# A change to a kernel

A Trainium2 kernel in Tile. Each change is traced through the code before it is run; then its result is given, and at the end why.

## The inputs

From the reference program:

~~~python
D_MODEL = 1024
BATCH = 1
SEQ = 512
DEPTH = 1
EPS = 1e-6
A_GROUPS = 8
A_GROUP_DIM = D_MODEL // A_GROUPS
A_WIDTH = A_GROUPS * A_GROUP_DIM
CHUNK = 128
B_HEADS = 8
B_HEAD_DIM = D_MODEL // 16
B_V_DIM = 2 * B_HEAD_DIM
QK_WIDTH = B_HEADS * 2 * B_HEAD_DIM
B_WIDTH = B_HEADS * B_V_DIM
Q_BLOCK = 128
IN_COLS = 2 * A_WIDTH + 2 * QK_WIDTH + B_WIDTH
N_GROUPS = 4
EXPERTS_PER_GROUP = 8
N_EXPERTS = N_GROUPS * EXPERTS_PER_GROUP
TOP_K = 2
D_EXPERT = D_MODEL // 4
MOE_BLOCK = 128
CHUNK_2 = 64
SB_BLOCK = 128
DN_HEADS = 4
DN_DK = 128
DN_DV = 128
DN_CONV = 4
SB_HEADS = 8
SB_DH = 64
DN_WIDTH = DN_HEADS * DN_DV
SB_WIDTH = SB_HEADS * SB_DH
N_BRANCH = 2
A_QKV1 = 2 * DN_HEADS * DN_DK + DN_WIDTH
A_Z1 = A_QKV1 + DN_WIDTH
A_B1 = A_Z1 + DN_HEADS
A_A1 = A_B1 + DN_HEADS
B_QKV1 = A_A1 + 3 * SB_WIDTH
B_Z1 = B_QKV1 + SB_WIDTH
G1 = B_Z1 + N_BRANCH * D_MODEL
PROJ_WIDTH = G1
_drawn_inputs = setup_inputs
def setup_inputs(seed=0):
    out = dict(first_inputs(seed))
    for name, value in second_inputs(seed + 1).items():
        if name != "x":
            out[name + "_2"] = value
    return out
def setup_inputs(seed=0):
    import zlib
    import numpy as np
    out = dict(_drawn_inputs(seed))
    spreads = {}
    factors = {'v_norm_g': 3.841,
     'b_s': 3.051,
     'q_norm_g': 4.395,
     'k_norm_g': 2.943,
     'lambda_k1': 5.281,
     'lambda_q2': 5.657,
     'sub_norm_g': 4.047,
     'b_gate': 3.865,
     'b_rg': 6.009,
     'b_re': 4.889,
     'norm_gain_2': 5.877,
     'b_gate_2': 8.0,
     'dn_out_gain_2': 8.0,
     'sb_q_gain_2': 8.0,
     'sb_k_gain_2': 8.0}
    for name, (base, spread) in spreads.items():
        noise = np.random.default_rng([zlib.crc32(name.encode()), seed]).standard_normal(out[name].shape)
        drawn = base * np.exp(spread * noise) if base else spread * noise
        out[name] = __import__('jax').numpy.asarray(drawn.astype(out[name].dtype))
    for name, factor in factors.items():
        out[name] = (out[name] * factor).astype(out[name].dtype)
    return out
~~~

## The kernel

This version passes the check below. Parts that the changes do not touch are left out, as marked.

~~~python
import math
from contextlib import ExitStack, contextmanager, nullcontext
import concourse.bass as bass
import concourse.tile as tile
from concourse import mybir
from concourse._compat import with_exitstack
from concourse.masks import make_identity
F = mybir.dt.float32
R = mybir.dt.float32r
I32 = mybir.dt.int32
BF = mybir.dt.bfloat16
AF = mybir.ActivationFunctionType
OP = mybir.AluOpType
AX = mybir.AxisListType
PSUM = bass.MemoryType.PSUM
P = 128
# ... lines 17 to 23 left out
    K.tc.cur_priority = value
    yield
    K.tc.cur_priority = old
def rsqrt_newton(K, out, src, scale, n, tag):
# ... lines 28 to 31 left out
    eng.tensor_scalar(v, src, scale, EPS, op0=OP.mult, op1=OP.add)
    ti = t.bitcast(I32)
    eng.tensor_scalar(ti, v.bitcast(I32), 1, None, op0=OP.logical_shift_right)
    eng.tensor_scalar(y.bitcast(I32), ti, -1.0, float(0x5F3759DF), op0=OP.mult, op1=OP.add)
    for it in range(3):
        eng.scalar_tensor_tensor(t, y, -0.5, y, op0=OP.mult, op1=OP.mult)
        eng.tensor_mul(t, t, v)
        last = eng.scalar_tensor_tensor(out if it == 2 else y, t, 1.5, y, op0=OP.add, op1=OP.mult)
    return last
def split_scaled(K, H, L, src, gain):
    K.nc.scalar.activation(H, src, AF.Copy, scale=gain)
    return K.nc.vector.scalar_tensor_tensor(L, src, gain, H.bitcast(F), op0=OP.mult, op1=OP.subtract)
def split_plain(K, H, L, src, eng=None):
    with K.tc.issue_after(K.h_after.ins) if K.h_after is not None else nullcontext():
        K.last_h = K.nc.scalar.copy(H, src)
    return (eng or K.nc.vector).tensor_sub(L, src, H.bitcast(F))
def load_w(K, W, n0, width, nk, name, hook=None):
    parts = []
    for q in range(0, nk, 4):
        raw = K.wp.tile([P, 4, width], F, name=f"raw_{name}_{q}", tag="raw", bufs=K.nraw)
        with K.tc.issue_after(K.load_after.ins) if K.load_after is not None else nullcontext():
            K.nc.sync.dma_start(raw, W[q * P:(q + 4) * P, n0:n0 + width].rearrange("(c p) n -> p c n", p=P))
        parts.append(raw)
        if q == 0 and hook is not None:
            hook()
    return parts
def dense(K, xs, W, n0, nk, evac, name, stationary="x", width=512, hook=None):
# ... lines 59 to 93 left out
def row_rms(K, src, out, name, both=False):
    nc = K.nc
    ss = K.sm.tile([P, 4, 2], F, name=f"ss_{name}", tag="ss")
    for t in range(4):
        for half in range(2):
            junk = K.sp.tile([P, 512], F, name=f"junk_{name}_{half}_{t}", tag=("junk", "jo")[half if both else 0],
                             bufs=(2, 1)[half if both else 0])
            if both and half:
                nc.vector.tensor_tensor_reduce(out=junk, in0=src[half][:, t], in1=src[half][:, t], op0=OP.mult, op1=OP.add,
# ... lines 103 to 108 left out
def const_cols(K, I, name, entries, dma):
    nc = K.nc
    rows = K.cp.tile([P, P], F, name=f"crows_{name}", tag="crows")
    cols = K.cp.tile([P, P], F, name=f"ccols_{name}")
# ... lines 113 to 118 left out
        K.c_off[key] = (cols, off)
# ... lines 120 to 123 left out
def consts_early(K, I):
    K.ident = K.cp.tile([P, P], F, name="ident")
    make_identity(K.nc, K.ident)
    K.c_off = {}
# ... lines 128 to 130 left out
    K.cc = colf
    const_cols(K, I, "a", [("g1", I["norm1_g"][0].rearrange("(c p) -> c p", p=P))], K.nc.scalar)
def consts(K, I):
# ... lines 134 to 136 left out
    const_cols(K, I, "b", [
        ("gq", I["q_norm_g"]), ("gk", I["k_norm_g"]), ("gsub", I["sub_norm_g"]), ("gv", I["v_norm_g"][0]),
        ("bg", seg("b_gate")), ("g2", seg("norm2_g")), ("g3", seg("norm_gain_2")), ("bg2", seg("b_gate_2")),
        ("gdn", I["dn_out_gain_2"]), ("cw", I["conv_w_2"][0].rearrange("k (c p) -> (k c) p", p=P)),
# ... lines 141 to 144 left out
def alibi(K):
# ... lines 146 to 148 left out
    base = K.cp.tile([P, 512], F, name="alibi")
# ... lines 150 to 153 left out
def neg_lambda(K, I):
    nc = K.nc
    lamv = K.sp.tile([P, 4, 64], F, name="lamv", tag="junk", bufs=2)
    for j, nm in enumerate(("lambda_q1", "lambda_k1", "lambda_q2", "lambda_k2")):
# ... lines 158 to 161 left out
    nc.vector.tensor_reduce(ls, lp, axis=AX.X, op=OP.add)
    nc.scalar.activation(ls, ls, AF.Exp)
    K.alog = K.cp.tile([P, 2, 4], F, name="alog")
    for j, nm in enumerate(("a_log_2", "dt_bias_2")):
        nc.sync.dma_start(K.alog[:, j], I[nm].to_broadcast((P, 4)))
    nc.scalar.activation(K.alog[:, 0], K.alog[:, 0], AF.Exp)
    nlam = K.sm.tile([P, 1], F, name="nlam")
    nc.vector.scalar_tensor_tensor(nlam, ls[:, 1:2], -0.2, ls[:, 0:1], op0=OP.add, op1=OP.subtract)
    return nlam
def first_attention(K, I, hs, filler):
# ... lines 172 to 174 left out
    def load_half(hh):
        tok = {}
        ssq = {}
        for nm, n0 in (("q", 2048), ("k", 3072)):
            T = K.t8.tile([P, 4, 512], F, name=f"{nm}tok{hh}", tag="t8")
            ss = K.sm.tile([P, 4, 8], F, name=f"ss{nm}{hh}")
            def ev(t, acc, T=T, ss=ss, nm=nm):
# ... lines 182 to 184 left out
                nc.vector.tensor_reduce(ss[:, t], junk.rearrange("p (g d) -> p g d", d=64), axis=AX.X, op=OP.add)
# ... lines 186 to 192 left out
            for t in range(4):
                v = T[:, t].rearrange("p (g d) -> p g d", d=64)
                nc.vector.tensor_mul(v, v, r[:, 8 * t:8 * t + 8].unsqueeze(2).to_broadcast((P, 8, 64)))
            tok[nm] = T
        V = K.t8.tile([P, 4, 512], F, name=f"vtok{hh}", tag="t8")
# ... lines 198 to 204 left out
    def scores(hh, j, Q, Kt):
# ... lines 206 to 208 left out
        for i, (src, g) in enumerate(((Q, "gq"), (Kt, "gk"))):
# ... lines 210 to 219 left out
        for b in range(4):
# ... lines 221 to 223 left out
            for i, (u, w) in enumerate(((0, 2), (0, 3), (1, 2))):
# ... lines 225 to 227 left out
            for c in range(2):
                nc.vector.tensor_tensor_reduce(
                    out=s[:, c, offs[b]:offs[b] + Ln], in0=pss[c][:, :Ln], in1=bias[:, 512 - Ln:],
                    op0=OP.add, op1=OP.max, scale=1.0, scalar=-3.0e38, accum_out=mx[:, b, c:c + 1])
        nc.vector.tensor_scalar_mul(mx, mx, -1.0)
        for b in range(4):
            for c in range(2):
                sl = s[:, c, offs[b]:offs[b] + P * (b + 1)]
                nc.scalar.activation(sl, sl, AF.Exp, bias=mx[:, b, c:c + 1], accum_out=sums[:, c, b:b + 1])
        rec = K.sm.tile([P, 2, 4], F, name=f"rec{h}", tag="rec", bufs=2)
        nc.vector.reciprocal(rec, sums)
# ... lines 239 to 241 left out
    def mix(st, V, O):
        h, cs, s, rec, coef, offs = st
        pso = K.psb.tile([P, 4, P], F, name=f"pso{h}", tag="ob", bufs=1)
        for b in range(4):
            sl = slice(offs[b], offs[b] + P * (b + 1))
            nc.vector.scalar_tensor_tensor(s[:, 0, sl], s[:, 1, sl], coef[:, b:b + 1], s[:, 0, sl],
                                           op0=OP.mult, op1=OP.add)
# ... lines 249 to 258 left out
        nc.vector.tensor_mul(O[:, :, cs], pso, rec[:, 0].unsqueeze(2).to_broadcast((P, 4, P)))
    def finish(hh, O):
        ss = K.sm.tile([P, 4, 4], F, name=f"sso{hh}")
        for t in range(4):
            junk = K.sp.tile([P, 512], F, name=f"jo{hh}{t}", tag="jo", bufs=1)
            nc.scalar.activation(junk, O[:, t], AF.Square)
            nc.vector.tensor_reduce(ss[:, t], junk.rearrange("p (g d) -> p g d", d=P), axis=AX.X, op=OP.add)
        r = K.sm.tile([P, 16], F, name=f"ro{hh}")
        rsqrt_newton(K, r, ss.rearrange("p a b -> p (a b)"), 1.0 / P, 16, f"o{hh}")
        for t in range(4):
            v = O[:, t].rearrange("p (g d) -> p g d", d=P)
            nc.vector.tensor_mul(v, v, r[:, 4 * t:4 * t + 4].unsqueeze(2).to_broadcast((P, 4, P)))
# ... lines 271 to 295 left out
        K.tc.cur_priority = p0 + 20000
        tok = nxt
    return halves, nxt
def gate_values(K, I, hs):
    nc = K.nc
    Vs = []
    for n in range(2):
        V = K.t8.tile([P, 4, 512], F, name=f"va{n}", tag="t8")
        ss = K.sm.tile([P, 4, 4], F, name=f"ssva{n}")
        def ev(t, acc):
# ... lines 306 to 308 left out
            nc.vector.tensor_reduce(ss[:, t], junk.rearrange("p (g d) -> p g d", d=P), axis=AX.X, op=OP.add)
# ... lines 310 to 317 left out
def gating(K, I, hs, Vs):
# ... lines 319 to 331 left out
    for n in range(2):
        z = K.sp.tile([P, 4, 512], F, name=f"z{n}", tag="s", bufs=2)
        for gg in range(4):
# ... lines 335 to 338 left out
            nc.vector.scalar_tensor_tensor(
                z[:, gg].rearrange("p (t s) -> p t s", s=P), ps, K.cc("gv", g),
                wb[:, 1, g:g + 1].to_broadcast((P, 4, P)), op0=OP.mult, op1=OP.add)
# ... lines 342 to 349 left out
def gate_unit(K, hs, Wg, g0, bkey, n, br, pool, tag):
    nc = K.nc
    g = pool.tile([P, 4, 512], F, name=f"g_{bkey}{br}{n}", tag=tag)
    def evg(t, acc):
        with after(K):
            nc.scalar.activation(g[:, t], acc, AF.Tanh, bias=K.cc(bkey, 8 * br + 4 * n + t), scale=0.5)
        nc.vector.tensor_scalar(g[:, t], g[:, t], 0.5, 0.5, op0=OP.mult, op1=OP.add)
# ... lines 357 to 378 left out
def first_block(K, I, dbg):
# ... lines 380 to 388 left out
    K.alibi = alibi(K)
# ... lines 390 to 393 left out
        h.append((K.t8.tile([P, 4, 512], R, name=f"hH{half}", tag="t8"),
                  K.t8.tile([P, 4, 512], R, name=f"hL{half}", tag="t8")))
# ... lines 396 to 402 left out
    for n in range(2):
        m = K.sp.tile([P, 4, 512], F, name=f"m1{n}", tag="s", bufs=2)
        for br, (ys, Wu) in enumerate(((ya, "w_up_a"), (yb, "w_up_b"))):
# ... lines 406 to 410 left out
def out_and_logits(K, I, m, xr):
    nc = K.nc
    wr = K.cp.tile([P, 8, 36], F, name="wr")
    K.br = K.cp.tile([P, 36], F, name="br")
    with K.tc.issue_after(K.sq_last.ins) if m is not None else nullcontext():
# ... lines 416 to 421 left out
    K.g2b = gg[:, 0]
    nc.scalar.dma_start(K.g2b, I["norm2_g"].to_broadcast((P, 1024)))
    G2 = K.t8r.tile([P, 2, 1024], F, name="G2", tag="t8r")
    K.Gs = [G2[:, 0], G2[:, 1], gg[:, 1]]
    for G in K.Gs:
        nc.gpsimd.memset(G, 0.0)
    K.h2d = K.dp.tile([512, 1024], F, name="x1d")
    K.ss2 = K.sm.tile([P, 4, 2], F, name="ss_n2")
    K.pre = {}
    def prefetch(e):
        K.pre[e] = moe_weights(K, I, e)
    x1, K.lgh = [], []
    for n in range(2):
# ... lines 435 to 467 left out
        for t in range(4):
            if n:
                with K.tc.issue_after(rdone.ins):
# ... lines 471 to 473 left out
        K.lgh = lgh
        for q in range(0, 4, 2):
            xg = K.sp.tile([P, 2, 512], F, name=f"x1g{n}{q}", tag="aT", bufs=2)
            nc.gpsimd.tensor_mul(xg, xo[:, q:q + 2], K.g2b[:, 512 * n:512 * n + 512].unsqueeze(1).to_broadcast((P, 2, 512)))
            nc.sync.dma_start(K.h2d.rearrange("(t p) d -> p t d", p=P)[:, q:q + 2, 512 * n:512 * n + 512], xg)
        x1.append(xo)
    return x1
def router_consts(K):
    nc, V = K.nc, K.nc.vector
# ... lines 483 to 486 left out
    K.slot = K.cp.tile([P, P], F, name="slot")
    V.tensor_copy(K.slot, it[:, 0])
    K.pj = K.cp.tile([P, 9], F, name="pj")
    V.tensor_copy(K.pj, it[:, 1, 0:9])
    pf = K.pj[:, 0:1]
    K.mh = K.cp.tile([P, 2], F, name="mh")
    V.tensor_scalar(K.mh[:, 0:1], pf, 64.0, None, op0=OP.is_lt)
    V.tensor_scalar(K.mh[:, 1:2], pf, 64.0, None, op0=OP.is_ge)
    K.Cb = K.cp.tile([P, 4, 16, 11], BF, name="Cb")
    V.tensor_copy(K.Cb[:, :, :, 0], pf.unsqueeze(2).to_broadcast((P, 4, 16)))
    for t in range(4):
        V.memset(K.Cb[:, t, :, 1], float(t - 32))
    K.ustr = K.cp.tile([P, 2, P], BF, name="ustr")
    V.tensor_sub(K.ustr[:, 0], K.uinc, K.ident)
    V.tensor_copy(K.ustr[:, 1], K.ones)
    K.JJ = K.cp.tile([P, 64], F, name="JJ")
    V.tensor_add(K.JJ, K.ident[:, 0:64], K.ident[:, 64:128])
def router(K):
# ... lines 505 to 508 left out
    def tmp(*shape):
        nonlocal off
        n = 1
        for v in shape:
            n *= v
        a = scr[:, off:off + n]
        off += n
        if len(shape) == 2:
            a = a.rearrange("p (a b) -> p a b", b=shape[1])
        elif len(shape) == 3:
            a = a.rearrange("p (a b c) -> p a b c", b=shape[1], c=shape[2])
        return a
    V = nc.vector
    def bc(a, shape):
        return a.to_broadcast((P,) + shape)
    lg = tmp(4, 36)
    V.tensor_mul(lg, K.lgh, bc(r2.unsqueeze(2), (4, 36)))
    V.tensor_add(lg, lg, bc(K.br.unsqueeze(1), (4, 36)))
    jf = K.pj[:, 1:9]
    def first_max(src, n, mx, oh, fi):
        g = src.shape[2]
        V.tensor_reduce(mx, src, axis=AX.X, op=OP.max)
        V.tensor_tensor(oh, src, bc(mx.unsqueeze(3), (4, g, n)), op=OP.is_equal)
        V.tensor_mul(oh, oh, bc(jf[:, :n].unsqueeze(1).unsqueeze(1), (4, g, n)))
        V.tensor_reduce(fi, oh, axis=AX.X, op=OP.min)
        V.tensor_tensor(oh, oh, bc(fi.unsqueeze(3), (4, g, n)), op=OP.is_equal)
    le = lg[:, :, 4:36].rearrange("p t (g e) -> p t g e", e=8)
    lgg = lg[:, :, 0:4].unsqueeze(2)
    m1, oh1, m2, oh2 = tmp(4, 4), tmp(4, 4, 8), tmp(4, 4), tmp(4, 4, 8)
    gm, ohg = tmp(4, 1), tmp(4, 1, 4)
    first_max(le, 8, m1, oh1, tmp(4, 4))
    le2 = tmp(4, 4, 8)
    V.scalar_tensor_tensor(le2, oh1, NEG, le, op0=OP.mult, op1=OP.add)
    first_max(lgg, 4, gm, ohg, tmp(4, 1))
    first_max(le2, 8, m2, oh2, tmp(4, 4))
    og = ohg.rearrange("p t o g -> p t (o g)")
    E1, E2 = oh1, oh2
    V.tensor_mul(E1, E1, bc(og.unsqueeze(3), (4, 4, 8)))
    V.tensor_mul(E2, E2, bc(og.unsqueeze(3), (4, 4, 8)))
    M = K.sm.tile([P, 5, 32], BF, name="Mcount")
    Mv = M[:, 0:4].rearrange("p t e -> p (t e)")
    E1f, E2f = (a.rearrange("p t g e -> p (t g e)") for a in (E1, E2))
    V.tensor_add(Mv, E1f, E2f)
    pre = K.sm.tile([P, 5, 32], BF, name="precount")
    V.memset(pre[:, 0], 0.0)
    for t in range(4):
        V.tensor_add(pre[:, t + 1], pre[:, t], M[:, t])
    psp = K.psb.tile([P, 5, 32], F, name="pspos", tag="b", bufs=3)
    nc.tensor.matmul(psp[:, 0:4], K.ustr[:, 0], M[:, 0:4], start=True, stop=False)
    nc.tensor.matmul(psp[:, 0:4], K.ustr[:, 1], pre[:, 0:4], start=False, stop=True)
    nc.tensor.matmul(psp[:, 4], K.ustr[:, 1], pre[:, 4], start=True, stop=True)
    K.posm = K.cp.tile([P, 4, 32], F, name="posm")
    big = tmp(4, 32)
    V.tensor_scalar(big.rearrange("p t e -> p (t e)"), Mv, -1.0e6, 1.0e6, op0=OP.mult, op1=OP.add)
    V.tensor_add(K.posm, big, psp[:, 0:4])
    def parts(src, out, n, eng):
        for i in range(3):
            eng.tensor_copy(out(i), src if n is None else bc(src.unsqueeze(2), (4, n)))
            if i < 2:
                eng.tensor_sub(src, src, out(i) if n is None else out(i)[:, :, 0])
    rp = tmp(4)
    nc.gpsimd.tensor_copy(rp, r2)
    parts(rp, lambda i: K.Cb[:, :, :, 2 + i], 16, nc.gpsimd)
    K.gi = K.cp.tile([P, 16], I32, name="gi")
    K.rs = K.cp.tile([P, 16], F, name="rslot")
    K.cs = K.cp.tile([P, 16], F, name="cslot")
    K.rd = K.cp.tile([P, 2, 16], F, name="rdup")
    def dispatch(k0, nk, c0, c1):
        nco = c1 - c0
        psd = K.psb.tile([P, nk, nco], F, name=f"psdisp{k0}_{c0}", tag="b", bufs=3)
        for k in range(k0, k0 + nk):
            D = one_hot(K, k)
            for t in range(4):
                nc.tensor.matmul(psd[:, k - k0], D[:, t].rearrange("p a b -> p (a b)"), K.Cb[:, t, k, c0:c1],
                                 start=(t == 0), stop=(t == 3))
        sb = K.sm.tile([P, nk, nco], F, name=f"sbd{k0}_{c0}")
        last = V.tensor_copy(sb, psd)
        ks = slice(k0, k0 + nk)
        if c0 == 0:
            last = slot_index(K, sb, K.gi[:, ks], K.rs[:, ks], nk, f"{k0}")
            dup_rows(K, K.rd[:, :, ks], K.rs[:, ks], f"{k0}")
        if c1 == 11:
            w = K.sm.tile([P, nk, 2], F, name=f"sw{k0}")
            V.tensor_reduce(w, sb[:, :, 5 - c0:11 - c0].rearrange("p k (j i) -> p k j i", i=3), axis=AX.X, op=OP.add)
            V.tensor_scalar(w[:, :, 0], w[:, :, 0], K.mh[:, 0:1], None, op0=OP.mult)
            V.scalar_tensor_tensor(K.cs[:, ks], w[:, :, 1], K.mh[:, 1:2], w[:, :, 0], op0=OP.mult, op1=OP.add)
        return last
    K.dispatch = dispatch
    done = dispatch(0, 2, 0, 5).ins
    mxc = tmp(1)
    with K.tc.issue_after(done):
# ... lines 600 to 631 stand in the diff
                              K.slot[:, 0:64].unsqueeze(1).unsqueeze(1).to_broadcast((P, 4, 2, 64)), op=OP.is_equal)
    return D
def slot_index(K, sb, gi, rs, nk, nm):
    V = K.nc.vector
    f = K.sm.tile([P, nk], F, name=f"sidx{nm}")
    V.scalar_tensor_tensor(f, sb[:, :, 1], 128.0, sb[:, :, 0], op0=OP.mult, op1=OP.add)
    V.tensor_scalar(f, f, 1.0, 4096.0, op0=OP.mult, op1=OP.add)
    last = V.tensor_copy(gi, f)
    V.tensor_add(rs, sb[:, :, 2], sb[:, :, 3])
    V.tensor_add(rs, rs, sb[:, :, 4])
    return last
def dup_rows(K, rd, rs, nm):
    nc = K.nc
    ps = K.psb.tile([P, 2, rs.shape[1]], F, name=f"psrd{nm}", tag="b", bufs=3)
    for j in range(2):
        for h in range(2):
            nc.tensor.matmul(ps[64 * h:64 * h + 64, j], K.ident[:, 64 * j:64 * j + 64], rs, start=True, stop=True,
                             tile_position=(0, 64 * h))
    nc.vector.tensor_copy(rd, ps)
def moe_weights(K, I, e, dyn=False):
    nc = K.nc
    if dyn:
        def src(w):
            return I[w][0][bass.ds(e, 1)].rearrange("o a b -> (o a) b")
        nm = "d"
    else:
        def src(w):
            return I[w][0][e]
        nm = str(e)
    w13 = []
    for q in range(2):
        t = K.t8.tile([P, 4, 512], F, name=f"w13_{nm}_{q}", tag="t8")
        for j, w in enumerate(("w1", "w3")):
            nc.sync.dma_start(t[:, :, 256 * j:256 * j + 256],
                              src(w)[512 * q:512 * q + 512, :].rearrange("(p c) n -> p c n", p=P))
        w13.append(t)
    if dyn or e % 3 == 2:
        w2 = K.wp.tile([P, 2, 1024], F, name=f"w2_{nm}", tag="raw", bufs=K.nraw)
    else:
        w2 = K.t8.tile([P, 2, 1024], F, name=f"w2_{nm}", tag="t8")
    nc.sync.dma_start(w2, src("w2").rearrange("(c p) n -> p c n", p=P))
    return w13, w2
def gather_rows(K, G, idx):
    K.nc.gpsimd.indirect_dma_start(out=G, out_offset=None, in_=K.h2d[:, :],
                                   in_offset=bass.IndirectOffsetOnAxis(ap=idx, axis=0),
                                   bounds_check=511, oob_is_err=False)
def pack_rows(K, G, nm):
    nc = K.nc
    S = K.sp.tile([P, 8, 2, 2, 64], R, name=f"S{nm}", tag="s", bufs=2)
    for q in range(2):
        ps = K.psb.tile([P, 4, 2, 64], F, name=f"psG{nm}{q}", tag="b", bufs=3)
        for d in range(4):
            nc.tensor.transpose(ps[:, d].rearrange("p a b -> p (a b)"), G[:, 512 * q + d:512 * q + 512:4], K.ident)
        H, L = S[:, 4 * q:4 * q + 4, :, 0], S[:, 4 * q:4 * q + 4, :, 1]
        nc.scalar.copy(H, ps)
        nc.vector.tensor_sub(L, ps, H.bitcast(F))
    return S
def expert_in(K, S, js, w13, rd, nm, mid=None):
    nc = K.nc
    acc = [K.psd.tile([P, 512], F, name=f"acc_e{nm}{j}", tag="acc") for j in js]
    for k in range(0, 8, 2):
        wH = K.wp.tile([P, 2, 512], R, name=f"ewH{nm}_{k}", tag="wH", bufs=K.nwh)
        wL = K.wp.tile([P, 2, 512], R, name=f"ewL{nm}_{k}", tag="wL", bufs=K.nwh)
        for kk in range(2):
            K.last_split = spl = split_plain(K, wH[:, kk], wL[:, kk], w13[k // 4][:, k % 4 + kk],
                                             nc.gpsimd if k + kk in K.pool_split else None)
        for kk in range(2):
            d = k + kk
            for a, j in zip(acc, js):
                st = S[:, d, j].rearrange("p a b -> p (a b)")
                nc.tensor.matmul(a, st, wH[:, kk], start=(d == 0), stop=False)
                mm = nc.tensor.matmul(a, st, wL[:, kk], start=False, stop=(d == 7))
        K.last_in = mm
        if mid is not None and k == 2:
            with K.tc.issue_after(spl.ins), K.tc.issue_after(mm.ins):
                mid()
    out = []
    for a, j in zip(acc, js):
        pre = K.sp.tile([P, 512], F, name=f"pre{nm}{j}", tag="bias", bufs=2)
        nc.scalar.activation(pre, a, AF.Copy, scale=rd[:, j:j + 1])
        pm = K.psb.tile([P, 4, 64], F, name=f"pm{nm}{j}", tag="b", bufs=3)
        for f in range(4):
            nc.tensor.matmul(pm[:, f], pre[:, f * P:f * P + P], K.JJ, start=True, stop=True)
        th = K.sp.tile([P, 2, 64], F, name=f"th{nm}{j}", tag="th", bufs=2)
        nc.scalar.activation(th, pm[:, 0:2], AF.Tanh, scale=0.5)
        hid = K.sp.tile([P, 2, 64], F, name=f"hid{nm}{j}", tag="hid", bufs=2)
        nc.vector.scalar_tensor_tensor(th, th, 1.0, pm[:, 0:2], op0=OP.add, op1=OP.mult)
        nc.vector.scalar_tensor_tensor(hid, th, 0.5, pm[:, 2:4], op0=OP.mult, op1=OP.mult)
        out.append(hid)
    return out
def expert_out(K, po, j, hid, w2):
    for n in range(2):
        for f in range(2):
            K.nc.tensor.matmul(po[n][64 * j:64 * j + 64], hid[:, f], w2[:, f, 512 * n:512 * n + 512],
                               start=(f == 0), stop=(f == 1), tile_position=(0, 64 * j))
def slot_map(K, D, nm):
    nc = K.nc
    ps = K.psb.tile([P, 512], BF, name=f"psD{nm}", tag="b", bufs=3)
    for t in range(4):
        nc.tensor.transpose(ps[:, t * P:t * P + P], D[:, t].rearrange("p a b -> p (a b)"), K.negm[:, 0])
    DT = K.sp.tile([P, 512], R, name=f"DT{nm}", tag="jo", bufs=1)
    nc.scalar.copy(DT, ps)
    return DT
def split_out(K, po, cs, nm):
    H, L = (K.sp.tile([P, 2, 512], R, name=f"Y{c}{nm}", tag="aT", bufs=2) for c in "HL")
    for n in range(2):
        split_scaled(K, H[:, n], L[:, n], po[n], cs)
    return H, L
def combine(K, H, L, DT, x, nm):
    nc = K.nc
    for t in range(4):
        for n in range(2):
            acc = K.psb.tile([P, 512], F, name=f"psc{nm}{t}{n}", tag=("b", "ob")[n], bufs=(3, 1)[n])
            nc.tensor.matmul(acc, DT[:, t * P:t * P + P], H[:, n], start=True, stop=False)
            nc.tensor.matmul(acc, DT[:, t * P:t * P + P], L[:, n], start=False, stop=True)
            nc.vector.tensor_add(x[n][:, t], x[n][:, t], acc)
def experts(K, S, w, rd, nm, mids):
    hid = []
    for j in range(2):
        hid += expert_in(K, S, [j], w[j][0], rd, f"{nm}{j}_", mids[j])
        if j == 0 and K.after_in is not None:
            K.after_in()
    po = [K.psd.tile([P, 512], F, name=f"po{nm}_{n}", tag="acc") for n in range(2)]
    for j in range(2):
        expert_out(K, po, j, hid[j], w[j][1])
    return po
# ... lines 758 to 786 stand in the diff
                DTs[k] = slot_map(K, one_hot(K, k), f"{k}")
        po = experts(K, Ss[k], w, K.rd[:, :, k], f"{k}", [lambda: mid(0), lambda: mid(1)])
        H, L = split_out(K, po, K.cs[:, k:k + 1], f"{k}")
        if k < 15:
            K.after_in = lambda H=H, L=L, k=k: combine(K, H, L, DTs[k], x1, f"{k}")
        else:
            combine(K, H, L, DTs[k], x1, f"{k}")
    return x1
def overflow(K, I, G, x1):
    nc, tc = K.nc, K.tc
    V = nc.vector
    pd = K.dp.tile([32, P, 4, 2], F, name="posd")
    rv = nc.values_load(K.mxi[0:1, 0:1], min_val=0, max_val=512)
    with tc.If(rv > 64):
        both = K.sp.tile([P, 32, 4, 2], F, name="posb", tag="ovf", bufs=1)
        V.tensor_copy(both[:, :, :, 0], K.posm.rearrange("p t e -> p e t"))
        V.tensor_copy(both[:, :, :, 1], K.ce.rearrange("p t e -> p e t"))
        nc.sync.dma_start(pd.rearrange("e p t i -> p e t i"), both)
        roff = K.cp.tile([P, 1], F, name="roff")
        V.memset(roff, -64.0)
        with tc.For_i(0, 4) as r:
            with tc.For_i(0, 32) as e:
                pe = K.sp.tile([P, 4, 2], F, name="pe", tag="ovp", bufs=1)
                nc.sync.dma_start(pe, pd[bass.ds(e, 1)].rearrange("o p t i -> (o p) t i"))
                V.tensor_scalar(pe[:, :, 0], pe[:, :, 0], roff, None, op0=OP.add)
                C = K.sp.tile([P, 4, 8], BF, name="ovC", tag="ovC", bufs=1)
                V.tensor_copy(C[:, :, 0:5], K.Cb[:, :, 0, 0:5])
                for i in range(3):
                    V.tensor_copy(C[:, :, 5 + i], pe[:, :, 1])
                    V.tensor_sub(pe[:, :, 1], pe[:, :, 1], C[:, :, 5 + i])
                D = K.sp.tile([P, 4, 2, 64], BF, name="ovD", tag="junk", bufs=2)
                V.tensor_tensor(D.rearrange("p t a b -> p t (a b)"), pe[:, :, 0:1].to_broadcast((P, 4, P)),
                                K.slot.unsqueeze(1).to_broadcast((P, 4, P)), op=OP.is_equal)
                ps = K.psb.tile([P, 1, 8], F, name="ovps", tag="b", bufs=3)
                for t in range(4):
                    nc.tensor.matmul(ps[:, 0], D[:, t].rearrange("p a b -> p (a b)"), C[:, t], start=(t == 0), stop=(t == 3))
                sb = K.sm.tile([P, 1, 8], F, name="ovsb")
                V.tensor_copy(sb, ps)
                gi = K.sm.tile([P, 1], I32, name="ovgi")
                rs = K.sm.tile([P, 1], F, name="ovrs")
                slot_index(K, sb, gi, rs, 1, "ov")
                rd = K.sm.tile([P, 2, 1], F, name="ovrd")
                dup_rows(K, rd, rs, "ov")
                cs = K.sm.tile([P, 1], F, name="ovcs")
                V.tensor_reduce(cs, sb[:, 0, 5:8], axis=AX.X, op=OP.add)
                gather_rows(K, G, gi)
                S = pack_rows(K, G, "ov")
                w13, w2 = moe_weights(K, I, e, dyn=True)
                hid = expert_in(K, S, [0, 1], w13, rd[:, :, 0], "ov")
                po = [K.psd.tile([P, 512], F, name=f"poov_{n}", tag="acc") for n in range(2)]
                for j in range(2):
                    expert_out(K, po, j, hid[j], w2)
                DT = slot_map(K, D, "ov")
                H, L = split_out(K, po, cs, "ov")
                combine(K, H, L, DT, x1, "ov")
            V.tensor_scalar(roff, roff, -128.0, None, op0=OP.add)
def consts2(K):
    nc = K.nc
    c = K.cp
    K.ones = c.tile([P, P], F, name="ones")
    nc.gpsimd.memset(K.ones, 1.0)
    K.uinc = c.tile([P, P], F, name="uinc")
    nc.gpsimd.affine_select(out=K.uinc, in_=K.ones, pattern=[[1, P]], base=0, channel_multiplier=-1,
                            compare_op=OP.is_ge, fill=0.0)
    up = K.sp.tile([P, P], F, name="upper", tag="junk", bufs=2)
    nc.vector.tensor_sub(up, K.uinc, K.ident)
    K.negm = c.tile([P, 2, P], BF, name="negm")
    nc.vector.tensor_copy(K.negm[:, 0], K.ident)
    nc.vector.tensor_scalar(K.negm[:, 1], up, -NEG, NEG, op0=OP.mult, op1=OP.add)
    xi = K.sp.tile([P, 2, P], I32, name="xi", tag="jo", bufs=1)
    nc.gpsimd.iota(xi[:, 0], [[1, P]], base=0, channel_multiplier=0)
    nc.gpsimd.iota(xi[:, 1], [[0, P]], base=0, channel_multiplier=1)
    nc.vector.tensor_tensor(xi[:, 0], xi[:, 0], xi[:, 1], op=OP.bitwise_xor)
    xf = K.sp.tile([P, P], F, name="xf", tag="bias", bufs=2)
    nc.vector.tensor_copy(xf, xi[:, 0])
    lm = [K.sp.tile([P, 4, P], F, name=f"lm{i}", tag="aT", bufs=2) for i in range(2)]
    lm = [lm[lb // 4][:, lb % 4] for lb in range(6)]
    for lb in range(6):
        nc.vector.scalar_tensor_tensor(lm[lb], xf, float(2 ** lb), up, op0=OP.is_ge, op1=OP.mult)
    for lb in range(5):
        nc.vector.tensor_sub(lm[lb], lm[lb], lm[lb + 1])
    K.mask0 = c.tile([P, 2, P], F, name="mask0")
    K.maskl = c.tile([P, 4, P // 2], F, name="maskl")
# ... lines 870 to 881 left out
    K.ntri = c.tile([P, 2, P], R, name="ntri")
    low = K.sp.tile([P, 2, P], F, name="low", tag="junk", bufs=2)
    nc.vector.tensor_scalar(low[:, 0], K.uinc, 1.0, -1.0, op0=OP.mult, op1=OP.add)
    nc.vector.tensor_scalar(low[:, 1], K.ones, -1.0, None, op0=OP.mult)
    nc.vector.tensor_copy(K.ntri, low)
def bcast3(a, n):
    return a.unsqueeze(2).to_broadcast((P, a.shape[1], n))
def delta_inputs(K, I, hs, W):
# ... lines 890 to 892 left out
    for ti, nm in enumerate(("k", "q", "v")):
# ... lines 894 to 896 left out
        T = K.t8.tile([P, 4, 512], F, name=f"tok2{nm}", tag="t8")
        def ev(h, acc, nm=nm, U=U, T=T, col0=col0, ti=ti):
# ... lines 899 to 901 left out
            nc.scalar.activation(y, acc, AF.Copy, scale=K.cc("cw", 36 + j0))
            nc.scalar.copy(U[:, h, 3:515], acc)
            for j in range(3):
                nc.vector.scalar_tensor_tensor(y, U[:, h, j:j + 512], K.cc("cw", 12 * j + j0), y, op0=OP.mult, op1=OP.add)
            nc.scalar.activation(th, y, AF.Tanh, scale=0.5)
            nc.vector.scalar_tensor_tensor(y, th, 1.0, y, op0=OP.add, op1=OP.mult)
# ... lines 908 to 913 left out
            else:
                nc.scalar.copy(dst, ps)
                nc.scalar.activation(th.rearrange("p (t d) -> p t d", d=P), ps, AF.Square)
                nc.vector.tensor_reduce(ss[:, ti, :, h], th.rearrange("p (t d) -> p t d", d=P), axis=AX.X, op=OP.add)
        K.pool_split = (0, 1) if nm == "k" else (1, 3)
# ... lines 919 to 925 left out
def delta_gates(K, I, BA):
# ... lines 927 to 930 left out
    nc.vector.tensor_scalar(beta, beta, 0.5, 0.5, op0=OP.mult, op1=OP.add)
# ... lines 932 to 935 left out
    nc.scalar.activation(l, l, AF.Exp, scale=-1.0)
    nc.scalar.activation(l, l, AF.Ln, bias=1.0)
    g = K.sm.tile([P, 4, 4], F, name="gdel")
    nc.vector.scalar_tensor_tensor(g, a, 0.0, l, op0=OP.max, op1=OP.add)
# ... lines 940 to 949 left out
    nc.scalar.activation(ex, ex, AF.Exp)
# ... lines 951 to 953 left out
def delta_prep(K, t, tok, r, dg, qT, kqT):
# ... lines 955 to 979 left out
    nc.scalar.activation(DL, DL, AF.Exp, scale=-1.0)
    nc.scalar.activation(DU, DU, AF.Exp)
# ... lines 982 to 992 left out
    MT, T, Tt, X = (W5[:, i] for i in range(4))
    for h in range(4):
        nc.scalar.activation(X[:, h], pk[:, h], AF.Copy, scale=beta[:, 4 * t + h:4 * t + h + 1])
    nc.vector.tensor_mul(X, X, DL)
    nc.vector.tensor_mul(kqT[:, t], pq, DU)
    pm = K.psb.tile([P, 4, P], F, name=f"psMT{t}", tag="b", bufs=3)
    for h in range(4):
        nc.tensor.transpose(pm[:, h], X[:, h], K.ident)
# ... lines 1001 to 1003 left out
    idb = K.ident.unsqueeze(1).to_broadcast((P, 4, P))
    nc.vector.tensor_mul(T, X, mb(1))
# ... lines 1006 to 1011 left out
def delta_level(K, sts, lb):
# ... lines 1013 to 1017 left out
    for st in sts:
        MT, T, Tt, X = (st["W5"][:, i] for i in (0, 1, 2, 3 + lb % 2))
        Te, Xe, Xo, To = half_blocks(T, lb, 0), half_blocks(X, lb, 0), half_blocks(X, lb, 1), half_blocks(Tt, lb, 1)
        vs.append((st, Te, To, Xe, X, Tt))
        nc.gpsimd.memset(Xo, 0.0)
        px = out(st, "X")
        for h in range(4):
            nc.tensor.matmul(px[:, h], MT[:, h], Te[:, h], start=True, stop=True)
        nc.vector.tensor_mul(Xe, px, K.maskl[:, lb - 1].rearrange("p (n b) -> p n b", b=2 ** lb).unsqueeze(1)
                             .to_broadcast((P, 4, 64 >> lb, 2 ** lb)))
    for st, Te, To, Xe, X, Tt in vs:
# ... lines 1029 to 1032 left out
    for st, Te, To, Xe, X, Tt in vs:
        p1 = out(st, "Tt", "ob", 1)
        for h in range(4):
            nc.tensor.matmul(p1[:, h], X[:, h], To[:, h], start=True, stop=True)
        nc.vector.tensor_sub(To, To, p1)
def delta_corner(K, sts, b):
# ... lines 1039 to 1041 left out
        return K.psb.tile([P, 4, b], F, name=f"ps{nm}{st['t']}c{b}", tag=tag, bufs=bufs)
# ... lines 1043 to 1046 left out
    for st in sts:
        MT, T, Tt, X = (st["W5"][:, i] for i in range(4))
        px = out(st, "X")
        for up, lo in pairs:
            mm(px, MT, T, up, lo, up)
        for i, (up, lo) in enumerate(pairs):
            (nc.vector.tensor_copy if i else nc.scalar.copy)(X[lo, :, up], px[lo])
    if b < 64:
        for st in sts:
            MT, T, Tt, X = (st["W5"][:, i] for i in range(4))
            p2 = out(st, "T")
            for up, lo in pairs:
                mm(p2, Tt, X, lo, lo, up)
            for up, lo in pairs:
                nc.vector.tensor_sub(T[lo, :, up], T[lo, :, up], p2[lo])
    for st in sts:
        MT, T, Tt, X = (st["W5"][:, i] for i in range(4))
        p1 = out(st, "Tt", "ob", 1)
        for up, lo in pairs:
            mm(p1, X, Tt, lo, up, lo)
# ... lines 1067 to 1081 left out
def delta_scan(K, tok, dg, qT, wT, kqT, O):
# ... lines 1083 to 1085 left out
    for t in range(4):
# ... lines 1087 to 1106 left out
        if t < 3:
# ... lines 1108 to 1111 left out
            if t:
                for h in range(4):
                    nc.vector.scalar_tensor_tensor(Sn[:, h], S[:, h], ex[:, 1, 4 * t + h:4 * t + h + 1], pS[:, h],
                                                   op0=OP.mult, op1=OP.add)
# ... lines 1116 to 1118 left out
def after(K):
    return K.tc.issue_after(K.act_mark.ins) if K.act_mark is not None else nullcontext()
OFFS = [0, 512, 896, 1152, 1280]
GROUPS = [(0, 1), (1, 2), (2, 4)]
def stick_qk(K, c2, Q, Kt):
    nc = K.nc
    qk = K.t8r.tile([P, 4, 512], R, name=f"qkbT{c2}", tag="t8r")
    for i, (src, gk) in enumerate(((Q, "gsq"), (Kt, "gsk"))):
        ps = K.psb.tile([P, 512], F, name=f"psqkb{c2}_{i}", tag="b", bufs=3)
        for t in range(4):
            nc.tensor.transpose(ps[:, t * P:t * P + P], src[:, t, c2 * P:c2 * P + P], K.ident)
        split_scaled(K, qk[:, 2 * i], qk[:, 2 * i + 1], ps, K.cc(gk))
    return qk
def stick_keep(K, h, qk):
# ... lines 1133 to 1137 left out
    for i, (k0, k1) in enumerate(GROUPS):
# ... lines 1139 to 1152 left out
        if h == 0 and k0 == 0:
            with K.tc.issue_after(ab.ins), K.tc.issue_after(K.tanh_last.ins):
                K.act_mark = nc.scalar.preload_act_table_set("natural_log_exp_and_others")
        with after(K):
            nc.scalar.activation(l, l, AF.Exp, scale=-1.0)
        K.ln_last = nc.scalar.activation(l, l, AF.Ln, bias=1.0)
        nc.vector.scalar_tensor_tensor(sp, z, 0.0, l, op0=OP.max, op1=OP.add)
# ... lines 1160 to 1162 left out
def stick_mix(K, h, st, po, V):
# ... lines 1164 to 1166 left out
    for k0, k1 in GROUPS:
# ... lines 1168 to 1180 left out
        nc.scalar.activation(LS[:, o], LS[:, o], AF.Exp)
# ... lines 1182 to 1199 left out
def second_block(K, I, x2, x2d):
# ... lines 1201 to 1204 left out
    K.h_after = K.sq_last
# ... lines 1206 to 1209 left out
        h.append((K.t8.tile([P, 4, 512], R, name=f"h3H{half}", tag="t8"),
                  K.t8.tile([P, 4, 512], R, name=f"h3L{half}", tag="t8")))
# ... lines 1212 to 1214 left out
    K.pool_split, K.load_after, K.h_after = (), None, None
# ... lines 1216 to 1218 left out
    def sq(i, t, src):
        junk = K.sp.tile([P, 512], F, name=f"jb{i}{t}", tag="junk", bufs=2)
        nc.scalar.activation(junk, src, AF.Square)
        nc.vector.tensor_reduce(ssb[:, i, t], junk.rearrange("p (g d) -> p g d", d=64), axis=AX.X, op=OP.add)
# ... lines 1223 to 1235 left out
    K.tc.cur_priority = p0 + 10000
# ... lines 1237 to 1241 left out
    V = K.t8.tile([P, 4, 512], F, name="vbtok", tag="t8")
# ... lines 1243 to 1245 left out
    for i, T in enumerate((Q, Kt)):
# ... lines 1247 to 1256 left out
        dense(K, hs, W, n0, 8, ev, nm, stationary="w")
        return Z
    def silu2_unit(n0, nm):
        z = K.t8.tile([P, 4, 512], F, name=nm, tag="t8")
        def evz(t, acc):
            th = K.sp.tile([P, 512], F, name=f"t{nm}{t}", tag="junk", bufs=2)
            K.tanh_last = nc.scalar.activation(th, acc, AF.Tanh, scale=0.5)
            nc.vector.scalar_tensor_tensor(z[:, t], th, 1.0, acc, op0=OP.add, op1=OP.mult)
        dense(K, hs, W, n0, 8, evz, nm, stationary="w")
        return z
    za = silu2_unit(1536, "za")
    with prio(K, p0):
# ... lines 1269 to 1279 left out
        for t in range(4):
            junk = K.sp.tile([P, 512], F, name=f"jo2{t}", tag="kT", bufs=2)
            nc.scalar.activation(junk, O[:, t], AF.Square)
            nc.vector.tensor_reduce(sso[:, 4 * t:4 * t + 4], junk.rearrange("p (g d) -> p g d", d=P), axis=AX.X, op=OP.add)
# ... lines 1284 to 1294 left out
    K.tc.cur_priority = p0 + 20000
    with prio(K, p0 + 30000):
        K.pool_split = (1, 3)
        gates = {(n, br): raw_unit(4104 + 1024 * br + 512 * n, f"gr{n}{br}") for n, br in ((0, 0), (0, 1), (1, 0))}
    K.pool_split = ()
    stick(K, Q, Kt, V, zb)
    K.tc.cur_priority = p0 + 40000
    K.act_mark = K.ln_last
    for (n, br), g in gates.items():
        for t in range(4):
            with after(K):
                nc.scalar.activation(g[:, t], g[:, t], AF.Tanh, bias=K.cc("bg2", 8 * br + 4 * n + t), scale=0.5)
            nc.vector.tensor_scalar(g[:, t], g[:, t], 0.5, 0.5, op0=OP.mult, op1=OP.add)
# ... lines 1308 to 1332 left out
def body(ctx: ExitStack, tc, I, O, dbg=None):
    K = Ctx()
    K.tc, K.nc = tc, tc.nc
    nc = tc.nc
    K.nraw, K.nwh = 2, 2
    K.act_mark = K.load_after = K.h_after = None
    K.pool_split = ()
    K.cp = ctx.enter_context(tc.tile_pool(name="cp", bufs=1))
    K.wp = ctx.enter_context(tc.tile_pool(name="wp", bufs=2))
    K.t8 = ctx.enter_context(tc.tile_pool(name="t8", bufs=12))
    K.t8r = ctx.enter_context(tc.tile_pool(name="t8r", bufs=2))
    K.psd = ctx.enter_context(tc.tile_pool(name="psd", bufs=4, space=PSUM))
    K.psb = ctx.enter_context(tc.tile_pool(name="psb", bufs=3, space=PSUM))
    K.dp = ctx.enter_context(tc.tile_pool(name="dp", bufs=1, space=bass.MemoryType.DRAM))
# ... lines 1347 to 1358 left out
    with ExitStack() as s1:
        K.sm = s1.enter_context(tc.tile_pool(name="sm", bufs=1))
        K.sp = s1.enter_context(tc.tile_pool(name="sp", bufs=2))
# ... lines 1362 to 1369 left out
        if dbg not in ("x1", "b2"):
            x = moe(K, I, x)
    if dbg in ("x1", "x2"):
        store(O, x)
        return
    K.sm = ctx.enter_context(tc.tile_pool(name="sm2", bufs=1))
    K.sp = ctx.enter_context(tc.tile_pool(name="sp2", bufs=2))
# ... lines 1377 to 1398 left out
~~~

## The check

Each version is built for the chip and then run in the instruction-level simulator with its race detector on. The run must end, and the outputs must be finite and agree with the reference within bounds. A version can fail by a data race, a semaphore race, a deadlock, NaN or inf, wrong values, a read of memory that it has not written, or a refusal by the build. The simulator fills memory that was never written with NaN and refuses most reads of bytes that still belong to an earlier tile. Tile gives a tile its slot at its first write; tiles of one tag take their slots in the order in which the code first writes them, while other ready work may be reordered; a deadlock over slots is found when the kernel is built.

## Change 1, to the kernel above

~~~diff
--- before.py
+++ after.py
@@ -600,32 +600,32 @@
         V.tensor_reduce(mxc, psp[:, 4], axis=AX.X, op=OP.max)
     K.mxi = K.cp.tile([P, 1], I32, name="mxi")
     V.tensor_copy(K.mxi, mxc)
-    eg = tmp(4, 4)
-    with K.tc.issue_after(done):
+    K.ce = K.cp.tile([P, 4, 32], F, name="ce")
+    def weights():
+        eg = tmp(4, 4)
         V.tensor_sub(eg, lg[:, :, 0:4], bc(gm, (4, 4)))
-    nc.scalar.activation(eg, eg, AF.Exp)
-    gate = tmp(4)
-    V.tensor_reduce(gate, eg, axis=AX.X, op=OP.add)
-    V.reciprocal(gate, gate)
-    d12, e2 = tmp(4, 4), tmp(4)
-    with K.tc.issue_after(done):
+        nc.scalar.activation(eg, eg, AF.Exp)
+        gate = tmp(4)
+        V.tensor_reduce(gate, eg, axis=AX.X, op=OP.add)
+        V.reciprocal(gate, gate)
+        d12, e2 = tmp(4, 4), tmp(4)
         V.tensor_sub(d12, m2, m1)
-    V.tensor_mul(d12, d12, og)
-    V.tensor_reduce(e2, d12, axis=AX.X, op=OP.add)
-    nc.scalar.activation(e2, e2, AF.Exp)
-    den = tmp(4)
-    V.tensor_scalar_add(den, e2, 1.0)
-    V.reciprocal(den, den)
-    cw = tmp(2, 4)
-    V.tensor_mul(cw[:, 0], gate, den)
-    V.tensor_mul(cw[:, 1], cw[:, 0], e2)
-    K.ce = K.cp.tile([P, 4, 32], F, name="ce")
-    c2 = tmp(4, 32)
-    for i, (o, E) in enumerate(((K.ce, E1), (c2, E2))):
-        V.tensor_mul(o, E.rearrange("p t g e -> p t (g e)"), bc(cw[:, i].unsqueeze(2), (4, 32)))
-    V.tensor_add(K.ce, K.ce, c2)
-    V.tensor_copy(c2, K.ce)
-    parts(c2.rearrange("p t (k j) -> p t k j", j=2), lambda i: K.Cb[:, :, :, 5 + i:11:3], None, V)
+        V.tensor_mul(d12, d12, og)
+        V.tensor_reduce(e2, d12, axis=AX.X, op=OP.add)
+        nc.scalar.activation(e2, e2, AF.Exp)
+        den = tmp(4)
+        V.tensor_scalar_add(den, e2, 1.0)
+        V.reciprocal(den, den)
+        cw = tmp(2, 4)
+        V.tensor_mul(cw[:, 0], gate, den)
+        V.tensor_mul(cw[:, 1], cw[:, 0], e2)
+        c2 = tmp(4, 32)
+        for i, (o, E) in enumerate(((K.ce, E1), (c2, E2))):
+            V.tensor_mul(o, E.rearrange("p t g e -> p t (g e)"), bc(cw[:, i].unsqueeze(2), (4, 32)))
+        V.tensor_add(K.ce, K.ce, c2)
+        V.tensor_copy(c2, K.ce)
+        parts(c2.rearrange("p t (k j) -> p t k j", j=2), lambda i: K.Cb[:, :, :, 5 + i:11:3], None, V)
+    K.weights = weights
 def one_hot(K, k):
     D = K.sp.tile([P, 4, 2, 64], BF, name=f"D{k}", tag="junk", bufs=2)
     K.nc.vector.tensor_tensor(D, K.posm[:, :, 2 * k:2 * k + 2].unsqueeze(3).to_broadcast((P, 4, 2, 64)),
@@ -758,29 +758,37 @@
 def moe(K, I, x1):
     nc, tc = K.nc, K.tc
     pre = K.pre
-    pre[2] = moe_weights(K, I, 2)
+    for e in range(2, 4):
+        pre[e] = moe_weights(K, I, e)
     router(K)
     for k in range(2):
         gather_rows(K, K.Gs[k], K.gi[:, k:k + 1])
-    overflow(K, I, K.Gs[2], x1)
-    K.dispatch(2, 4, 0, 11)
-    gather_rows(K, K.Gs[2], K.gi[:, 2:3])
     Ss, DTs = {}, {}
     def pack(k):
         Ss[k] = pack_rows(K, K.Gs[k % 3], str(k))
-        if k + 3 < 16:
+        if 0 < k < 13:
             gather_rows(K, K.Gs[k % 3], K.gi[:, k + 3:k + 4])
     pack(0)
     K.pool_split = (1, 3, 5, 7)
     K.after_in = None
     for k in range(16):
+        if k == 13:
+            for e in (26, 27, 28):
+                pre[e] = moe_weights(K, I, e)
+            K.after_in()
+            K.after_in = None
+            overflow(K, I, K.Gs[1], x1)
         w = [pre[e] if e in pre else moe_weights(K, I, e) for e in (2 * k, 2 * k + 1)]
         def mid(j):
             if j == 0:
                 if k == 0:
+                    K.weights()
+                    K.dispatch(2, 4, 0, 11)
+                    for g in (2, 3):
+                        gather_rows(K, K.Gs[g % 3], K.gi[:, g:g + 1])
                     K.dispatch(0, 2, 5, 11)
-                if k < 2:
-                    K.dispatch(6 + 5 * k, 5, 0, 11)
+                elif k < 3:
+                    K.dispatch(1 + 5 * k, 5, 0, 11)
             else:
                 if k < 15:
                     pack(k + 1)
~~~

### Trace

1. Hunks in order.
   - `router`: the gate arithmetic moves into a closure `weights()`, stored as `K.weights`. It touches `scr` through `tmp`, `K.ce` and `K.Cb` columns 5 to 10, and both `issue_after(done)` wrappers on the `tensor_sub`s go.
   - `moe` head: `pre[3]` is loaded early as well (tag `t8`). `overflow`, `dispatch(2,4,0,11)` and the gather of 2 leave the head.
   - `pack`: it gathers only for 0 < k < 13.
   - Loop: at k=13 experts 26 to 28 are preloaded, `after_in` runs at once, and `overflow` runs with `Gs[1]`.
   - `mid(0)`: k=0 runs the weights, dispatch of 2..5, gathers 2 and 3, and dispatch (0,2,5,11). k=1 and k=2 run `dispatch(1+5*k, 5, 0, 11)`.

2. `weights()` as Python. It reads `lg`, `gm`, `m1`, `m2`, `og`, `E1`, `E2`, `bc`, `tmp` and `parts`, all locals of `router` kept by closure. `off` stays nonlocal in `tmp`. The `tmp` calls are the old ones in the old order (eg, gate, d12, e2, den, cw, c2), and mxc and rp come earlier as before, so `scr` needs no more columns. Nothing in `router` after `first_max` rewrites those regions except the intended `E1`/`E2` products.

3. Is anything from `weights()` read before it is written? Outside `weights()`, `K.ce` is read only in `overflow`. `K.Cb` columns 5 to 10 are read by dispatches with c1=11. `router` calls only `dispatch(0, 2, 0, 5)`, which reads columns 0 to 4, written by `router_consts` and `parts(rp, ...)`. In `mid(0)` at k=0, `K.weights()` stands ahead of both c1=11 dispatches, and `K.ce` is written there, 13 trips before `overflow`. `K.cs[:, 0:2]` comes from `dispatch(0, 2, 5, 11)`, inside expert 0 and ahead of `split_out` for k=0. All written first.

4. `gi`, `rd` and `cs` coverage. Blocks are 0..1 (router), 2..5 (k=0), 6..10 (k=1, 1+5=6) and 11..15 (k=2, 1+10=11). All 16 are covered once. Gather g ≥ 4 happens in pack(g-3), in mid(1) of trip g-4. Gather 4 comes at k=0 after dispatch of 2..5. Gather 6 comes at k=2 after the k=1 dispatch, and gather 11 at k=7. `experts` evaluates `K.rd[:, :, k]` at k=2 from a dispatch traced at k=0. Each index has its value.

5. G buffers. Gathers 0 and 1 go to Gs[0] and Gs[1]. `pack(0)` reads Gs[0] and gathers nothing. Mid(0) then gathers 2 into Gs[2] and 3 into Gs[0], after that read in code. pack(1) reads Gs[1] and gathers 4 into Gs[1]. Middle trip: pack(7) reads Gs[1] and gathers 10 into Gs[1]. Last: pack(12) reads Gs[0] and gathers 15 into Gs[0]; pack(13) reads Gs[1] at k=12 and gathers none. At the top of k=13, Gs[2] holds 14, Gs[0] holds 15 and Gs[1] is spent. `overflow` takes exactly Gs[1].

6. Stale rows in Gs[1]. Empty slots get index 4096, which `bounds_check=511` skips, so they keep finite rows of pair 13. Previously `overflow` took `Gs[2]`, which held zeros when it was called. Their `rs` is a sum over no token, 0, so `activation(pre, a, AF.Copy, scale=rd...)` gives 0. The slot map and `cs` are 0 as well. The contribution is zero.

7. Could the deferred combine collide with `overflow`? `DT` uses tag `jo` with bufs=1, `Y` uses `aT` with bufs=2. At k=13 `K.after_in()` is combine(12), traced before `overflow`, so DT12, H12 and L12 end there; `DTov`, `YHov` and `YLov` follow. `K.after_in = None` then stops a second combine(12) in `experts(13)`. At the end of k=13 a fresh lambda is set for 13, run at k=14. k=15 combines directly. No pair is lost or doubled.

8. Tag `s`, bufs=2, at k=13: S13 is live (packed at k=12) and S12 ended with experts(12). `Sov` takes the free slot, then S14 takes it in mid(1). Two suffice.

9. Tag `t8`, 12 slots, around `overflow`. Before the change, experts 0 and 1 took 3 each (assuming the unseen prefetch loads them), expert 2 took 2 plus one `raw`, and overflow took 2: 10 plus whatever stays live, such as x1. Now 26%3=2 gives 2 plus `raw`, 27 gives 3, 28 gives 3, and overflow 2: again 10. `raw` holds w2_26 and w2_d, two against `K.nraw` of 2. Experts 24 and 25 were consumed by trip 12, traced earlier, so their slots free without anything behind `overflow`. The count equals the passing one.

10. `t8` at the head: 3+3+2+3 = 11 for experts 0 to 3. If the two x1 tiles sit in `t8`, that makes 13. The last load, w2_3, then waits for the first of expert 0's w13 tiles. Does that release need w2_3? `expert_in` for expert 0 needs `S0`, hence gather 0, `gi` and `router`. The printed part of these uses no `t8` tile and no sync DMA behind w2_3; the `h2d` stores on sync were issued earlier, and gathers are on gpsimd. Mid(0) also asks for no `t8`. The wait ends.

11. `scr` lives longer, until mid(0) of expert 0. Its pool and tag are in lines left out. In between come one `s`, `b` tiles, and two `wH` and `wL` tiles; if `scr` held one of few slots needed there it would block. An `s` slot would do: `scr` plus S0 fill two, and S1 comes only in mid(1), after the weights. For `junk`, D0 and D1 already coexisted with `scr`, and D2 follows the weights. No printed line shows a block.

12. Order edges. Mid runs under `issue_after(spl.ins)` and `issue_after(mm.ins)`; at k=2 the last split is index 3, on gpsimd, so gathers 2 and 3 queue behind it. Neither the split nor that matmul reads anything from `weights` or the dispatches, so no cycle forms. The dropped `issue_after(done)` edges were order only; data dependencies remain tracked.

13. PSUM in mid(0): psdisp is 4*11 fp32, one bank of tag `b`. Its 4 groups open and close one after another, so a later `start` clears only finished groups' bits. Overflow takes two acc, then two po of four `acc` slots, with po12 already read by `split_out`. Banks fit.

14. `pool_split` is now (1,3,5,7) inside `overflow`, so gpsimd does `tensor_sub` on w13 and H into L. All are SBUF, legal where GpSimd may not touch PSUM. The result is the same subtraction.

15. Forecast: no fault follows from the printed lines. The riskiest new access is overflow's gather into `Gs[1]` with S13 and experts 26 to 28 live. It closes with `if 0 < k < 13:`, which leaves that buffer spent, and with the slot count of step 9. What remains is `scr`'s unseen tag and the 13th `t8` tile, a possible deadlock over slots.

Verdict before the run: it passes the check (chance of passing: 80 in 100).

### Result

The version passed the check.

## Why change 1 passed

A near version read memory that it had not written, or went out of bounds:

~~~text
RuntimeError: Attempt to read data for sbuf tensor gi_4395 (id: 495) accessed memory that's uninitialized
~~~

From that version to this one:

~~~diff
--- before.py
+++ after.py
@@ -767,5 +767,5 @@
     def pack(k):
         Ss[k] = pack_rows(K, K.Gs[k % 3], str(k))
-        if k + 3 < 16:
+        if 0 < k < 13:
             gather_rows(K, K.Gs[k % 3], K.gi[:, k + 3:k + 4])
     pack(0)
@@ -785,5 +785,6 @@
                     K.weights()
                     K.dispatch(2, 4, 0, 11)
-                    gather_rows(K, K.Gs[2], K.gi[:, 2:3])
+                    for g in (2, 3):
+                        gather_rows(K, K.Gs[g % 3], K.gi[:, g:g + 1])
                     K.dispatch(0, 2, 5, 11)
                 elif k < 3:
~~~

The easiest place to break was the gather for pair 3. `router` fills `K.gi` only through `dispatch(0, 2, 0, 5)`, so just columns 0 and 1 are written when `pack(0)` runs. Columns 2 to 5 now come from `K.dispatch(2, 4, 0, 11)` inside `mid(0)` of trip 0, which is later.

Two lines keep this right. `if 0 < k < 13:` makes `pack(0)` gather nothing. `for g in (2, 3):`, placed after that dispatch, gathers both pairs once their indices exist. Pair 3 goes to `Gs[0]`, which `pack(0)` has already read.

The near version kept `if k + 3 < 16:`. Its `pack(0)` therefore read `K.gi[:, 3:4]` before any write, and its run stopped with a read of sbuf tensor `gi_4395`, "uninitialized". The message gives no column; by the code, column 3 in `pack(0)` is the only one that a gather reads before a dispatch has written it. For k ≥ 1 the two conditions agree, since k + 3 < 16 is k < 13.

Later indices are in time: gather 6 (trip 2) follows `dispatch(6, 5, 0, 11)` of trip 1, and gather 11 (trip 7) follows `dispatch(11, 5, 0, 11)` of trip 2.

The deciding rule, that a gather's read of its index column needs an earlier write of that column, comes from the stated check and the message. The order comes from the code.

On a chip. No chip run of this version is shown, and a pass in the simulator leaves that open.

The trace in hindsight. The forecast was right. Steps 4 and 5 decided it: `gi` blocks 0..1, 2..5, 6..10, 11..15, and `pack(0)` "gathers nothing". Neither named the read of column 3 that this avoids.

Step 15 is true but misses the point: `if 0 < k < 13:` does leave `Gs[1]` spent, yet the old `k + 3 < 16` has the same upper bound and does so too. The lower bound is what matters.

Step 6 is false: "they keep finite rows of pair 13". A slot empty in pair 13's gather keeps rows of pair 10 or earlier, or zeros, and later overflow trips keep earlier trips' rows. All are finite.

The pass settles the doubts about a slot deadlock in steps 10 and 11. Steps 9 to 11 rested on left-out lines for `x1`, the prefetch and `scr`.

To carry over. When a change delays the step that writes index columns, list every gather issued before the loop or in its first trip, prologue calls like `pack(0)` included, and check that the column each reads is already written.
